# A change to a kernel

A Trainium2 kernel in raw Bass. Each change is traced through the code before it is run; then its result is given, and at the end why.

## The inputs

From the reference program:

~~~python
D_MODEL = 1024
BATCH = 1
SEQ = 256
DEPTH = 1
RET_HEADS = 8
RET_DK = 64
RET_DV = 128
RET_CHUNK = 128
ROPE_BASE = 10000.0
SB_HEADS = 8
SB_DH = 64
SB_BLOCK = 128
PEER_HEADS = 8
N_KEYS = 128
N_EXPERTS = N_KEYS * N_KEYS
PEER_TOPK = 16
PEER_DKEY = 256
PEER_CHUNK = 128
EPS = 1e-6
RET_QK = RET_HEADS * RET_DK
RET_V = RET_HEADS * RET_DV
SB_W = SB_HEADS * SB_DH
IN_SIZES = (RET_QK, RET_QK, RET_V, RET_V, SB_W, SB_W, SB_W, D_MODEL, D_MODEL)
IN_WIDTH = sum(IN_SIZES)
DEPTH_2 = 2
CHUNK = 64
N_MIXERS = 2
N_A_LAYERS = (DEPTH_2 + 1) // 2
N_B_LAYERS = DEPTH_2 // 2
SGU_CHUNK = 2 * CHUNK
SGU_HALF = D_MODEL
SGU_GROUPS = 16
SGU_GROUP_DIM = SGU_HALF // SGU_GROUPS
RWKV_HEAD_DIM = 64
RWKV_HEADS = D_MODEL // RWKV_HEAD_DIM
DECAY_LORA = 64
AAA_LORA = 64
GATE_LORA = 160
GN_EPS = 64e-5
N_SHIFT_MIX = 6
FFN_DIM = 2816
CONV_WIDTH = 3
RMS_EPS = 1e-6
_drawn_inputs = setup_inputs
def setup_inputs(seed=0):
    out = dict(first_inputs(seed))
    for name, value in second_inputs(seed + 1).items():
        if name != "x":
            out[name + "_2"] = value
    return out
def setup_inputs(seed=0):
    import zlib
    import numpy as np
    out = dict(_drawn_inputs(seed))
    spreads = {}
    factors = {'ret_k_norm': 2.995,
     'ret_group_norm': 2.78,
     'sb_q_norm': 3.978,
     'sb_k_norm': 4.257,
     'sgu_b_in_2': 3.666,
     'sgu_g_v_2': 5.213,
     'rwkv_w1_2': 8.0,
     'rwkv_w2_2': 8.0,
     'rwkv_a0_2': 3.331,
     'rwkv_a1_2': 8.0,
     'rwkv_a2_2': 8.0,
     'rwkv_k_k_2': 3.266,
     'rwkv_ln_w_2': 3.01,
     'rwkv_ln_b_2': 7.784,
     'ffn_conv_b_2': 3.216}
    for name, (base, spread) in spreads.items():
        noise = np.random.default_rng([zlib.crc32(name.encode()), seed]).standard_normal(out[name].shape)
        drawn = base * np.exp(spread * noise) if base else spread * noise
        out[name] = __import__('jax').numpy.asarray(drawn.astype(out[name].dtype))
    for name, factor in factors.items():
        out[name] = (out[name] * factor).astype(out[name].dtype)
    return out
~~~

## The kernel

This version passes the check below. Parts that the changes do not touch are left out, as marked.

~~~python
import numpy as np
import concourse.bass as bass
from concourse import mybir
P = 128
D = 1024
KT = D // P
SEQ = 256
TC = SEQ // P
HEADS = 8
DK = 64
DV = 128
N_KEYS = 128
TOPK = 16
SLOTS = HEADS * TOPK
F = 2816
FBLOCKS = F // 256
RCH = 64
NRC = SEQ // RCH
PAIRS = 8
# ... lines 20 to 34 left out
CONST_AT = {}
# ... lines 36 to 62 left out
SPLIT_UNITS = [n for n in range(N_UNITS) if n not in WHOLE_UNITS]
HOST_ORDER = ("WIN", "BRET", "BSB", "WOUT", "WQ", "SV", "SU", "WS", "SOUT", "R", "K", "LORA1", "LORA2", "V", "GATE1", "GATE2", "WO")
IN_RING = {}
# ... lines 66 to 68 left out
SLOT_OF = [n % RAW_SLOTS if n < UNIT_AT["LORA1"] else (n - UNIT_AT["LORA1"]) % RAW_SLOTS for n in range(N_UNITS)]
BEFORE = [max([m for m in range(n) if SLOT_OF[m] == SLOT_OF[n]], default=None) for n in range(N_UNITS)]
N_WIN = 13
ROWS_RING = 8
# ... lines 73 to 76 left out
        self.at = {}
# ... lines 78 to 82 left out
        while self.next in self.held:
# ... lines 84 to 87 left out
        self.at[name] = (b, self.uses[b], self.fills[b])
        self.uses[b] += 1
        return self.at[name]
class Steps:
    def __init__(self, eng, sem):
        self.eng, self.sem, self.n = eng, sem, 0
    def mark(self, ins):
        ins.then_inc(self.sem, 1)
        self.n += 1
    def sync(self):
        self.eng.wait_ge(self.sem, self.n)
# ... lines 99 to 101 left out
def build(nc, d_x, d_const, d_param, d_rows, d_ring, d_k12, d_u, d_v, d_up, d_down, d_brow, d_final, d_out, upto=99):
    plan = BankPlan()
    sems = {}
    def S(name):
        if name not in sems:
            sems[name] = nc.alloc_semaphore(name)
        return sems[name]
    base = (nc.sbuf_base + 31) // 32 * 32
    total = (nc.sbuf_base + nc.sbuf_bytes_remaining - base) // 4
    def view(name, at, shape, dt=F32):
        return nc.alloc_sbuf_tensor_at(name, [P] + list(shape), dt, offset=base + 4 * at)
    at = 0
    def keep(name, shape, dt=F32):
        nonlocal at
# ... lines 116 to 118 left out
        t = view(name, at, shape, dt)
        at += n
# ... lines 121 to 123 left out
    K12_AT = at
# ... lines 125 to 127 left out
    XN_AT = at - TC * D
    XT = keep("XT", [KT, SEQ])
    XT_AT = at - KT * SEQ
    QK_GAIN_AT = at
    qk_gain = keep("qk_gain", [4, DK])
    stat = keep("stat", [512])
    EXTRA_AT = at
    at += 1536
    RING_AT = at
# ... lines 137 to 147 left out
    def C(name):
        a, w = CONST_AT[name]
        return const[:, a:a + w]
# ... lines 151 to 155 left out
    ident = C("ident")
    decay = C("decay").rearrange("p (h i) -> p h i", h=HEADS)
    cos, sin = (C(n).rearrange("p (c f) -> p c f", c=TC) for n in ("cos", "sin"))
# ... lines 159 to 171 left out
    assert a + 2048 <= total
# ... lines 173 to 181 left out
    oh = view("oh", a, [2, SLOTS, TOPK])
    a += 4096
    sc = view("sc", a, [TC, 16, N_KEYS])
    a += 4096
    cand = view("cand", a, [TC, HEADS, TOPK, TOPK])
    a += 4096
    top_v = view("top_v", a, [TC, 16, TOPK])
    a += 512
    top_i = view("top_i", a, [TC, 16, TOPK], U32)
    a += 512
    best = view("best", a, [TC, HEADS, TOPK])
    a += 256
    pos = view("pos", a, [TC, SLOTS], U32)
    a += 256
    pos12 = view("pos12", a, [2, TC, SLOTS], U32)
    a += 512
    pos12f = view("pos12f", a, [2, TC, SLOTS])
    a += 512
    pick = view("pick", a, [3, TC, SLOTS])
# ... lines 201 to 207 stand in the diff
    rows_at = [U_AT + D * i for i in range(ROWS_RING - 1)] + [EXTRA_AT]
    assert U_AT + D * (ROWS_RING - 1) <= total
    rows_raw = [view(f"rows_raw{i}", w, [D]) for i, w in enumerate(rows_at)]
    rows_lo = [view(f"rows_lo{i}", w, [D], F32R) for i, w in enumerate(rows_at)]
    rows_hi = [view(f"rows_hi{i}", XN_AT + D * i, [D], F32R) for i in range(2)]
    rows_hi_f = [t[:, :].bitcast(F32) for t in rows_hi]
# ... lines 214 to 220 stand in the diff
    pickT = [view("keys1T", QK_GAIN_AT, [SEQ]), keys2_weightT[:, 0, :], keys2_weightT[:, 1, :]]
    ROWS_AT = CONST_AT["cos"][0]
    MASKS_AT = CONST_AT["up_to"][0]
    onehot1 = view("onehot1", ROWS_AT, [4, N_KEYS])
# ... lines 225 to 231 stand in the diff
    b_v = view("b_v", BROW_AT, [D])
    b_s = view("b_s", BROW_AT + 1024, [8, P])
    ln_w = view("ln_w", BROW_AT + 2048, [PAIRS, DK])
    ln_b = view("ln_b", BROW_AT + 2560, [PAIRS, DK])
    uT = view("uT", ARENA_AT, [KT, SEQ])
# ... lines 237 to 247 left out
    xf_lo, xf_hi = x_lo, xu_hi
# ... lines 249 to 251 left out
    assert first_slots == [[2, 3], [0, 1]]
# ... lines 253 to 304 left out
    assert COMPACT_AT + 3 * P <= MASKS_AT
    ident_c = view("ident_c", CONST_AT["iota"][0], [DK])
# ... lines 307 to 325 left out
    PS = [nc.alloc_psum_tensor(f"bank{b}", [P, 512], F32) for b in range(8)]
# ... lines 327 to 340 left out
    def wait_drained(eng, name):
        b, k, _ = plan.at[name]
        eng.wait_ge(drained[b], k + 1)
    def drain(name, ins):
        ins.then_inc(drained[plan.at[name][0]], 1)
# ... lines 346 to 377 left out
    def bc(ap, shape):
        return ap.to_broadcast([P] + list(shape))
    with nc.Block() as block:
        @block.tensor
        def _(pe):
# ... lines 383 to 388 left out
            def full(name, ins):
                ins.then_inc(filled[plan.at[name][0]], 1)
# ... lines 391 to 393 left out
            def parts(n, kt):
                h = SPLIT_UNITS.index(n)
                hi, lo = (w[:, :].rearrange("p (k n) -> p k n", k=kt) for w in (hi_tile(h), unit_lo[SLOT_OF[n]]))
                return hi, lo, lambda: pe.wait_ge(S("unit_hi_ready"), h + 1), lambda: pe.wait_ge(S("unit_lo_ready"), h + 1)
# ... lines 398 to 414 left out
            def rows_first(name, n, x_hi_, x_lo_, i, groups):
# ... lines 416 to 418 left out
                for g, group in enumerate(groups):
                    units = [parts(n + half, 4) for half in group]
                    for c in range(TC):
                        if c and g == 0 and i:
                            transposes_of_tokens(i, c)
                        for half, (hi, _, wait_hi, _) in zip(group, units):
# ... lines 425 to 438 left out
                for half, (_, lo, _, wait_lo) in lows:
# ... lines 440 to 451 left out
            def rows(name, n, j, x_hi_, x_lo_, halves=2, arrived=None, tokens_last=False, between=None):
                outs = [fill((name, j, c)) for c in range(TC)]
                for half in range(halves):
                    hi, lo, wait_hi, wait_lo = parts(n + half, 4)
# ... lines 456 to 491 left out
            def cols(name, n, b, x_hi_, x_lo_, arrived=None):
                hi, lo, wait_hi, wait_lo = parts(n, KT)
# ... lines 494 to 564 left out
            def stick_sums(half):
                pe.wait_ge(S("softplus_ready"), half + 1)
                for h in range(4):
                    o = fill(("cum", 4 * half + h))
                    mm(o[:, 0:256], C("from_on"), SP[:, h, 0:256], start=True, stop=False)
                    mm(o[:, 128:256], C("ones"), SP[:, h, 256:384], start=False, stop=True)
                    full(("cum", 4 * half + h), mm(o[:, 256:384], C("from_on"), SP[:, h, 256:384], start=True, stop=True))
# ... lines 572 to 597 left out
            for j in range(N_WIN):
# ... lines 599 to 611 left out
                if 8 <= j <= 11:
                    ret_values(2 * j - 16)
                    ret_values(2 * j - 15)
                    plan.hold([("ry", h) for h in range(max(0, 2 * j - 18), 2 * j - 14)])
                if j == N_WIN - 1:
                    plan.hold([("proj", j, c) for c in range(TC)])
# ... lines 618 to 620 left out
                if 8 <= j <= 11:
                    plan.hold([("ry", 2 * j - 16), ("ry", 2 * j - 15)])
# ... lines 623 to 634 left out
            plan.hold([])
# ... lines 636 to 646 left out
            first_cols("pq", UNIT_AT["WQ"], xu_hi, x_lo, 1)
            for b in range(2, 8):
                cols("pq", UNIT_AT["WQ"] + b, b, xu_hi, x_lo)
            pe.wait_ge(S("k12_loaded"), 16)
            plan.next = 0
            for g in range(4):
                for b in (2 * g, 2 * g + 1):
                    wait_drained(pe, ("pq", b))
                for c in range(TC):
                    o = fill(("ps", c, g))
                    for j in range(4):
# ... lines 658 to 664 stand in the diff
                else:
                    pe.wait_ge(S("hidden_used"), t - 3)
# ... lines 667 to 680 stand in the diff
                    hidden(i * ROWS_RING + q, q, first)
            hidden_round(0, True)
            with pe.Fori(1, PICK_ROUND) as i:
                hidden_round(i)
            plan.next = 4
            for c in range(TC):
                pe.wait_ge(S("pick_ready"), c + 1)
                o = fill(("pk", c))
                for j in range(3):
                    t = nc.tensor.transpose(o[:, j * P:(j + 1) * P], pick[:, j, c, :], ident)
                full(("pk", c), t)
            for i in range(PICK_ROUND, HALF_ROUND):
                hidden_round(i)
            def gate_group(group, q):
                pe.wait_ge(S("onehots_ready"), group + 1)
                for j in range(4):
                    t = mm(PS[6 + q % 2][:, j * N_KEYS:(j + 1) * N_KEYS], onehot2[:, j, :], onehot1[:, j, :], start=True, stop=True)
                t.then_inc(S("gates_filled"), 1)
            for b in (6, 7):
# ... lines 700 to 710 stand in the diff
                return
            out_bank = lambda c, h: PS[4 + 2 * c + h][:, :]
            half_rows = lambda w, h: w[:, h * 512:(h + 1) * 512]
            tokens = lambda w, c: w[:, c * P:(c + 1) * P]
            whole_tile = [(c, h) for c in range(TC) for h in range(2)]
            def output(t, q, places=whole_tile, first=False, last=False):
                pe.wait_ge(S("a_hi_ready"), t + 1)
                for c, h in places:
                    mm(out_bank(c, h), tokens(a_hi[q % 2], c), half_rows(rows_hi[q % 2], h), start=first, stop=False, skip_group_check=True)
                pe.wait_ge(S("a_lo_ready"), t + 1)
                for c, h in places:
                    mm(out_bank(c, h), tokens(a_lo[q % 2], c), half_rows(rows_hi[q % 2], h), start=False, stop=False, skip_group_check=True)
                pe.wait_ge(S("v_lo_ready"), t + 1)
                for c, h in places:
                    m = mm(out_bank(c, h), tokens(a_hi[q % 2], c), half_rows(rows_lo[q], h), start=False, stop=last, skip_group_check=True)
# ... lines 726 to 728 left out
            pe.wait_ge(S("gates_applied"), GROUPS)
# ... lines 730 to 741 left out
            plan.next = 0
# ... lines 743 to 767 left out
            def cols_by_parts(name, n, b, x_hi_, x_lo_, hi_arrived, lo_arrived):
                hi, lo, wait_hi, wait_lo = parts(n, KT)
# ... lines 770 to 773 left out
                for k in range(KT):
                    hi_arrived(k)
                    for m in range(2):
                        mm(out_(m), tile(hi, k, m), x_hi_[:, k, :], start=k == 0 and m == 0, stop=False, skip_group_check=True)
                wait_lo()
                for k in range(KT):
                    for m in range(2):
                        mm(out_(m), tile(lo, k, m), x_hi_[:, k, :], start=False, stop=False, skip_group_check=True)
                for k in range(KT):
                    lo_arrived(k)
                    for m in range(2):
                        t = mm(out_(m), tile(hi, k, m), x_lo_[:, k, :], start=False, stop=k == KT - 1, skip_group_check=True)
                full((name, b), t)
                release_when_filled(n, (name, b))
            def feed_forward(l):
                plan.held = {0, 1, 2, 3} | {plan.at[("wo2" if l else "so", 1, c)][0] for c in range(TC)}
                transposes_of_norm(3 + 2 * l)
                plan.held = set()
                turned = {plan.at[("xt", 3 + 2 * l, b)][0] for b in range(4)}
                for b in set(range(8)) - turned:
                    pe.wait_ge(drained[b], plan.uses[b])
# ... lines 795 to 814 left out
                def up(n, s, before):
                    for v in range(2):
                        pe.wait_ge(S(f"up_hi{v}_ready"), n + (base_ + 1))
                        for m in range(2):
                            j = 2 * v + m
                            o = PS[j]
                            pe.wait_ge(S("up_used"), before * 4 + (4 * base_ + j + 1))
                            tile = lambda w, k: w[s][v][:, k, m * P:(m + 1) * P]
                            lo = up_lo[l]
# ... lines 824 to 1093 left out
            def out_rows(j, c):
                o = fill(("wo2", j, c))
                for half in range(2):
                    n = UNIT_AT["WO"] + 2 * j + half
                    hi, lo, wait_hi, wait_lo = parts(n, 4)
# ... lines 1099 to 1127 left out
        def _(sp):
            def load(n, free=False):
                if BEFORE[n] is not None and not free:
                    wait_released(sp, BEFORE[n])
                raw, src = unit_raw[SLOT_OF[n]], d_ring[IN_RING[n]]
                if n == UNIT_AT["LORA1"]:
                    for i in range(2):
                        sp.dma_start(lora1[:, 0, :, i, :], src[:, 512 * i:512 * i + 512].rearrange("p (k n) -> p k n", k=KT)).then_inc(raw_loaded[SLOT_OF[n]], 16)
                elif n == UNIT_AT["LORA2"]:
                    for i in range(2):
                        sp.dma_start(raw[DK * i:DK * i + DK, 0:D], src[0:DK, D * i:D * i + D]).then_inc(raw_loaded[SLOT_OF[n]], 16)
                else:
                    sp.dma_start(raw[:, :], src).then_inc(raw_loaded[SLOT_OF[n]], 16)
# ... lines 1141 to 1156 left out
            if upto >= 3:
# ... lines 1158 to 1162 left out
                with sp.Fori(1, N_KEYS // ROWS_RING) as i:
                    for q in range(ROWS_RING):
                        sp.wait_ge(S("hidden_filled"), i * ROWS_RING + (q + 1 - ROWS_RING))
                        sp.dma_start(rows_raw[q][:, :], d_u[i * ROWS_RING + q]).then_inc(S(f"u{q}_loaded"), 16)
            if upto >= 4:
                for q in range(ROWS_RING):
                    sp.wait_ge(S("hidden_filled"), N_KEYS - ROWS_RING + q + 1)
# ... lines 1170 to 1177 left out
                for n in range(RAW_SLOTS):
                    if upto >= 5 and n == 0:
                        sp.wait_ge(S("gates_applied"), GROUPS)
                        sp.dma_start(const[:, MASKS_AT:], d_const[:, MASKS_AT:]).then_inc(S("masks_loaded"), 16)
                    if upto >= 5:
                        sp.wait_ge(S("rows_used"), HALF_TILES)
# ... lines 1184 to 1193 left out
            def feed_loads(l):
# ... lines 1195 to 1204 left out
                before = UNIT_AT["WO" if l else "SOUT"]
# ... lines 1206 to 1208 left out
                wait_released(sp, before)
# ... lines 1210 to 1224 left out
            if upto >= 7:
# ... lines 1226 to 1237 left out
                for c in range(NRC):
                    for par in range(2):
                        src = vtok[RCH * (c % 2):RCH * (c % 2) + RCH, c // 2, :].rearrange("p (m q v) -> p m q v", m=PAIRS, q=2)[:, :, par, :]
                        sp.dma_start(vst[RCH * par:RCH * par + RCH, c, :, :], src).then_inc(S("vst_loaded"), 16)
# ... lines 1242 to 1265 left out
        def _(act):
# ... lines 1267 to 1290 left out
            def norm_split(i, gain, banks=range(4)):
                hi = xu_hi if i in (1, 3, 5) else x_hi
# ... lines 1293 to 1298 left out
            def units_ahead(last):
                while made[0] <= last:
# ... lines 1301 to 1308 left out
                    A(hi_tile(h)[:, :], unit_raw[SLOT_OF[n]][:, :], ACT.Copy).then_inc(S("unit_hi_ready"), 1)
            def copy(name, dst):
                o = wait_filled(act, name)
                drain(name, A(dst, o[:, :], ACT.Copy))
# ... lines 1313 to 1316 left out
            A(unit_hi[0][:, 0:1024], unit_raw[0][:, 0:1024], ACT.Copy).then_inc(S("first_half_hi_ready"), 1)
            wait_loaded(act, 0)
            A(unit_hi[0][:, 1024:], unit_raw[0][:, 1024:], ACT.Copy).then_inc(S("unit_hi_ready"), 1)
# ... lines 1320 to 1328 left out
            def rows_squared(p):
                for n in range(2):
                    h = 2 * p + n
                    act.wait_ge(S("ret_centred"), h + 1)
                    o = PS[plan.at[("ry", h)][0]]
# ... lines 1334 to 1341 left out
            for j in range(N_WIN):
# ... lines 1343 to 1380 left out
                if j in (8, 10):
                    act.wait_ge(S("minus_abs_ready"), (j - 6) // 2)
                    step(A(SP[:, :, :], SP[:, :, :], ACT.Exp))
                    A(SP[:, :, :], SP[:, :, :], ACT.Ln, bias=C("ones")[:, 0:1]).then_inc(S("ln_ready"), 1)
# ... lines 1385 to 1404 left out
            for b in range(8):
                units_ahead(min(UNIT_AT["WQ"] + 3 + b, UNIT_AT["SV"] - 1))
                if b % 2:
                    copy(("pq", b), qT[:, 2 * b:2 * b + 2, :])
            for g in range(4):
# ... lines 1410 to 1435 stand in the diff
            for c in range(TC):
# ... lines 1437 to 1453 stand in the diff
            half_round(HALF_ROUND, True)
            with act.Fori(HALF_ROUND + 1, N_KEYS // ROWS_RING) as i:
                half_round(i)
            hidden_lo_part(N_KEYS - 2, ROWS_RING - 2)
            hidden_gelu_of_sum(N_KEYS - 2, ROWS_RING - 2)
            hidden_lo_part(N_KEYS - 1, ROWS_RING - 1)
            if upto < 4:
                return
            def output_round(i, first=False):
                for q in range(ROWS_RING):
# ... lines 1464 to 1467 left out
                    A(rows_hi[q % 2][:, :], rows_raw[q][:, :], ACT.Copy).then_inc(S("v_hi_ready"), 1)
                    if first and q == 0:
                        act.wait_ge(S("gates_applied"), GROUPS)
                        act.wait_ge(S("hidden_filled"), N_KEYS)
                    A(a_hi[q % 2][:, :], table[:, t, :], ACT.Copy).then_inc(S("a_hi_ready"), 1)
                    if first and q == 0:
                        hidden_gelu_of_sum(N_KEYS - 1, ROWS_RING - 1)
                    if first and q == 2:
                        act.wait_ge(S("hidden_in_table"), N_KEYS - HALF_TILES)
# ... lines 1477 to 1488 left out
            for j in range(2):
                units_ahead(UNIT_AT["SV"] + 4 + 2 * j)
                for c in range(TC):
                    wait_drained(act, ("sv", j, c))
                    step.mark(A(vv[:, c, j * 512:(j + 1) * 512], vv[:, c, j * 512:(j + 1) * 512], ACT.Gelu))
# ... lines 1494 to 1505 left out
            for b in range(4):
# ... lines 1507 to 1509 left out
                A(y_hi[:, 2 * b:2 * b + 2, :], PS[plan.at[("sp", b)][0]][:, :], ACT.Copy).then_inc(S("y_hi_ready"), 1)
# ... lines 1511 to 1514 left out
            def feed_forward(l):
                base_ = FBLOCKS * l
                at_ = PARAM_AT[f"conv{l}"]
                before = (16 * 6 * l, 16 * 5 * l)
                def hi_up(n, s, turn, half=None):
                    for v in range(2) if half is None else (half,):
                        act.wait_ge(S(f"up{s}{v}_loaded"), turn + (before[s] + 16))
                        A(whole(up_hi[s][v]), whole(up_raw[l][s][v]), ACT.Copy).then_inc(S(f"up_hi{v}_ready"), 1)
                def hi_down(n, s, turn):
                    act.wait_ge(S(f"down{s}_loaded"), turn + (before[s] + 16))
                    A(whole(down_hi[s]), whole(down_raw[s]), ACT.Copy).then_inc(S("down_hi_ready"), 1)
                def block_(n, s, first):
                    if not first:
                        act.wait_ge(S("h_raw_ready"), n + (base_ - 1))
                    for j in range(4):
                        act.wait_ge(S("up_filled"), n * 4 + (4 * base_ + j + 1))
                        A(acc[:, s, j, :], PS[j][:, 0:SEQ], ACT.Copy).then_inc(S("tap2_ready"), 1)
                        act.wait_ge(S("z_added"), n * 4 + (4 * base_ + j + 1))
                        tap = lambda k: param[:, bass.ds(n * 16 + (at_ + 4 * j + k), 1)]
                        A(acc[:, s, j, :], PS[j][:, SEQ:], ACT.Identity, scale=tap(2), bias=tap(3)).then_inc(S("tap2_ready"), 1)
# ... lines 1535 to 1537 left out
                    A(whole(h_hi[s]), whole(h_raw[s]), ACT.Copy).then_inc(S("h_hi_ready"), 1)
# ... lines 1539 to 1569 left out
            for b in range(4):
                o = wait_filled(act, ("xt", 4, b))
                A(XT[:, 2 * b:2 * b + 2, :], o[:, :].rearrange("p (m t) -> p m t", m=2), ACT.Copy).then_inc(S("xt_copied"), 1)
            def mix_hi_of(name):
                _, x, _ = mixes[MIX.index(name)]
                for k in range(KT):
                    act.wait_ge(S("mix_ready"), KT * MIX.index(name) + k + 1)
                    A(splits[name][0][:, k, :], x[:, k, :], ACT.Copy, scale=col("norm_mix1", k)).then_inc(S("mx_hi_ready"), 1)
# ... lines 1578 to 1581 left out
            drain(("lora1",), A(lora[64:128, 0, :], o[64:128, 0:SEQ], ACT.Copy))
# ... lines 1583 to 1667 left out
            def bonus_sums(c):
                o = wait_filled(act, ("bo", c))
                drain(("bo", c), A(bonus[:, c, :], o[:, 0:PAIRS], ACT.Copy))
# ... lines 1671 to 1702 left out
            def yg_hi_of(th):
                for b in range(2):
                    act.wait_ge(S("yg_ready"), 2 * th + b + 1)
                    o = PS[plan.at[("yt", th, b)][0]]
                    A(yg_hi[:, 4 * b:4 * b + 4, th * P:(th + 1) * P], o[:, :].rearrange("p (j t) -> p j t", j=4), ACT.Copy).then_inc(S("yg_hi_ready"), 1)
# ... lines 1708 to 1717 left out
        def _(ve):
# ... lines 1719 to 1755 left out
            def lo_of(name, dst, hi, gain=None):
                o = wait_filled(ve, name)
                ve.wait_ge(S("turned_hi"), hi_made[name])
                for m in range(2):
                    src = o[:, m * SEQ:(m + 1) * SEQ]
# ... lines 1761 to 1766 left out
            def norm_split(i, gain, x_lo_):
                hi = xu_hi if i in (1, 3, 5) else x_hi
# ... lines 1769 to 1788 left out
            def head_norm(s):
# ... lines 1790 to 1796 left out
                x = [wait_filled(ve, ("proj", j, c))[:, :].rearrange("p (h d) -> p h d", h=HEADS) for c in range(TC)]
# ... lines 1798 to 1853 left out
            def stick_weights(half):
# ... lines 1855 to 1858 left out
                V.tensor_copy(stat[:, 480:481], C("ones")[:, 0:1]).then_inc(S("stick_log_ready"), 1)
# ... lines 1860 to 1862 left out
            def centred(p):
                sums = lambda h: stat[:, 384 + 2 * h:386 + 2 * h]
                rows_of = lambda h: wait_filled(ve, ("ry", h))[:, 0:SEQ].rearrange("p (c e) -> p c e", c=TC)
                for h in (2 * p, 2 * p + 1):
                    step.mark(V.tensor_reduce(sums(h), rows_of(h), AX, ALU.add))
                step.sync()
                for h in (2 * p, 2 * p + 1):
                    y = rows_of(h)
                    V.scalar_tensor_tensor(y, bc(sums(h).unsqueeze(2), [TC, DV]), -1.0 / DV, y, ALU.mult, ALU.add).then_inc(S("ret_centred"), 1)
# ... lines 1872 to 1932 left out
            if upto < 3:
                return
            norm_split(1, "norm_ffn", x_lo)
            for b in range(0, 8, 2):
                copy(("pq", b), qT[:, 2 * b:2 * b + 2, :].rearrange("p m t -> p (m t)"))
# ... lines 1938 to 1963 stand in the diff
                    for g in range(4):
                        wait_drained(ve, ("ps", n, g))
                step.mark(V.tensor_copy(index_bank, top_i[:, c, :, :]))
                step.mark(V.tensor_copy(first_iota, C("iota")[:, 0:TOPK]))
                v4 = top_v[:, c, :, :].rearrange("p (h j) k -> p h j k", j=2)
# ... lines 1969 to 1976 stand in the diff
                V.tensor_tensor(g4, best[:, c, :, :], bc(best[:, c, :, 0:1], [HEADS, TOPK]), ALU.subtract).then_inc(S("margin_ready"), 1)
                step(V.tensor_copy(pos12f[:, :, c, :], pos12[:, :, c, :]))
                i4 = index_bank.rearrange("p (h j) k -> p h j k", j=2)
                wait_filled(ve, ("ps", TC - 1, 3))
# ... lines 1981 to 2010 stand in the diff
                of = lambda j, q: pickT[j][:, bass.ds(n * 4 + q, 1)]
# ... lines 2012 to 2024 stand in the diff
                if first or second:
                    ve.wait_ge(S("hidden_used"), HALF_TILES)
                else:
                    ve.wait_ge(S("hidden_in_table"), n - 1)
                h = table[:, :, bass.ds(n * 4, 4)]
# ... lines 2030 to 2038 stand in the diff
                for q in range(ROWS_RING):
# ... lines 2040 to 2046 stand in the diff
                for q in range(ROWS_RING):
                    ve.wait_ge(S("v_hi_ready"), i * ROWS_RING + (q + 1))
                    V.tensor_tensor(rows_lo[q][:, :], rows_raw[q][:, :], rows_hi_f[q % 2], ALU.subtract).then_inc(S("v_lo_ready"), 1)
            def add_open_banks(sem, turn, ready, count):
                def add(c, h):
# ... lines 2052 to 2054 left out
                    V.tensor_tensor(x, PS[4 + 2 * c + h][:, :], x, ALU.add).then_inc(S(sem), 1)
# ... lines 2056 to 2068 left out
            V.tensor_tensor(ws[:, :, :], unit_raw[SLOT_OF[UNIT_AT["WS"]]][:, :].rearrange("p (g t) -> p g t", g=16), bc(C("up_to").unsqueeze(1), [16, P]), ALU.mult).then_inc(S("ws_ready"), 1)
# ... lines 2070 to 2077 left out
            def y_lo_of(b):
                ve.wait_ge(S("y_hi_ready"), b + 1)
                drain(("sp", b), V.tensor_tensor(y_lo[:, 2 * b:2 * b + 2, :], PS[plan.at[("sp", b)][0]][:, :],
                                                 y_hi[:, 2 * b:2 * b + 2, :].bitcast(F32), ALU.subtract))
            for b in range(4):
                o = wait_filled(ve, ("sp", b))
                for m in range(2):
                    n = 2 * b + m
                    y = o[:, m * SEQ:(m + 1) * SEQ].rearrange("p (c t) -> p c t", c=TC)
                    step.mark(V.scalar_tensor_tensor(y, y, col("g_v", n), bc(b_s[:, n, :].unsqueeze(1), [TC, P]), ALU.mult, ALU.add))
# ... lines 2088 to 2096 left out
            def feed_forward(l):
# ... lines 2098 to 2102 left out
                def block_(n, s, first):
                    tap = lambda j, k: param[:, bass.ds(n * 16 + (at_ + 4 * j + k), 1)]
                    for j in range(4):
                        z = PS[j][:, SEQ:]
# ... lines 2107 to 2156 left out
            def mix_lo_of(name):
                hi, lo = splits[name]
                _, x, _ = mixes[MIX.index(name)]
                for k in range(KT):
                    ve.wait_ge(S("mx_hi_ready"), KT * SPLIT.index(name) + k + 1)
                    V.scalar_tensor_tensor(lo[:, k, :], x[:, k, :], col("norm_mix1", k), hi[:, k, :].bitcast(F32), ALU.mult, ALU.subtract).then_inc(S("mx_lo_ready"), 1)
# ... lines 2163 to 2171 left out
            flat = lambda t: t[:, :, :].rearrange("p m t -> p (m t)")
            V.tensor_tensor_scan(flat(clT), starts[:, :], flat(sgT), 0.0, ALU.mult, ALU.add).then_inc(S("cl_ready"), 1)
            wait_filled(ve, ("k", 3))
            mixed("V")
            for b in range(4):
                ve.wait_ge(S("mix_ready"), KT * len(mixes))
                drain(("xt", 4, b), V.tensor_copy(stat[:, 482 + b:483 + b], C("ones")[:, 0:1]))
# ... lines 2179 to 2200 left out
            V.tensor_copy(stat[:, 481:482], C("ones")[:, 0:1]).then_inc(S("chunks_ready"), 1)
# ... lines 2202 to 2206 left out
            def step_state(c):
                o = eight(wait_filled(ve, ("ds", c)))
                step(V.tensor_tensor(o, o, st[c % 2][:, :, :], ALU.add))
                drain(("ds", c), V.tensor_tensor(st[(c + 1) % 2][:, :, :], o, bc(dec_end[:, :, c:c + 1], [PAIRS, DK]), ALU.mult))
# ... lines 2211 to 2228 left out
            def masked(c, name, dst, mask):
                o = wait_filled(ve, (name, c))
                drain((name, c), V.tensor_tensor(dst[:, :, :], eight(o), bc(mask[:, :].unsqueeze(1), [PAIRS, DK]), ALU.mult))
# ... lines 2232 to 2319 left out
            drain(("y_", c), V.tensor_tensor(ys[:, c, :, :], o, bc(each(64, c).unsqueeze(2), [PAIRS, DK]), ALU.subtract))
# ... lines 2321 to 2333 left out
        def _(g):
# ... lines 2335 to 2347 left out
            def unit_lo_piece(n, i, pieces):
                w = slice(i * UNIT_W // pieces, (i + 1) * UNIT_W // pieces)
                hi = hi_tile(SPLIT_UNITS.index(n))[:, w].bitcast(F32)
# ... lines 2351 to 2362 left out
            def hidden_into_table(m, groups):
                g.wait_ge(S("hidden_used"), m + (HALF_TILES + 1))
# ... lines 2365 to 2382 left out
            def activations_lo(i, q):
                g.wait_ge(S("a_hi_ready"), i * ROWS_RING + (q + 1))
                nc.gpsimd.tensor_tensor(a_lo[q % 2][:, :], table[:, i * ROWS_RING + q, :], a_hi_f[q % 2], ALU.subtract).then_inc(S("a_lo_ready"), 1)
# ... lines 2386 to 2437 left out
            TT(lora1[:, 1, :, :, :], lora1[:, 0, :, :, :], bc(lora_mix.unsqueeze(3), [KT, 2, DK]), ALU.mult).then_inc(S("lora1_scaled"), 1)
            g.wait_ge(S("lora1_scaled"), 1)
            TT(lora1[:, 0, :, :, :], lora1[:, 0, :, :, :], bc(gain.unsqueeze(2).unsqueeze(3), [KT, 2, DK]), ALU.mult).then_inc(S("lora1_scaled"), 1)
            nc.gpsimd.memset(lora[:, 3, :], 0.0).then_inc(S("lora_zeroed"), 1)
            g.wait_ge(S("masks_loaded"), 16)
            for dst, name in compact:
                nc.gpsimd.tensor_tensor(dst, C(name)[:, 0:DK], C(name)[:, DK:P], ALU.add).then_inc(S("compact_ready"), 1)
# ... lines 2445 to 2467 left out
            def first_sum(c):
                for b in range(2):
                    wait_drained(g, ("x", c, b))
                TT(m_inv[c][:, :, :], rb_x[c][:, :, 1, :], bc(ident_c[:, :].unsqueeze(1), [PAIRS, DK]), ALU.add).then_inc(S("r1_ready"), 1)
# ... lines 2472 to 2482 left out
def _constants():
    out = np.zeros((P, CONST_W), np.float32)
    def put(name, a):
        at, w = CONST_AT[name]
# ... lines 2487 to 2511 left out
def _layout(inputs):
    f = {k: np.asarray(v) for k, v in inputs.items()}
    z = np.float32
    def tiles(w, width=512):
# ... lines 2516 to 2523 left out
    for unit, n, at in ((lora1, "rwkv_w1_2", 0), (lora1, "rwkv_a1_2", 512), (gate1, "rwkv_g1_2", 0)):
# ... lines 2525 to 2553 left out
    wide = lambda a: np.broadcast_to(a.reshape(1, -1), (P, a.size))
# ... lines 2555 to 2576 left out
~~~

## The check

Each version is built for the chip and then run in the instruction-level simulator with its race detector on. The run must end, and the outputs must be finite and agree with the reference within bounds. A version can fail by a data race, a semaphore race, a deadlock, NaN or inf, wrong values, a read of memory that it has not written, or a refusal by the build. The simulator fills memory that was never written with NaN and refuses most reads of bytes that still belong to an earlier tile.

## Change 1, to the kernel above

~~~diff
--- before.py
+++ after.py
@@ -201,7 +201,8 @@
     a += 768
     HALF_TILES = N_KEYS // 2
     HALF_ROUND = HALF_TILES // ROWS_RING
-    EXP_ROUND, PICK_ROUND = 5, 6
+    EXP_ROUND, PICK_ROUND = 6, 7
+    SUM_PERIOD, OP_COST = 2320, 130
     table = view("table", RING_AT, [N_KEYS, SEQ])
     U_AT = RING_AT + N_KEYS * SEQ
     assert RING_AT + HALF_TILES * SEQ == ARENA_AT and a <= U_AT
@@ -214,7 +215,8 @@
     x_lo_hi = view("x_lo_hi", DECAY_AT, [2, XT_AT - DECAY_AT], F32R)
     x_lo, xu_hi = (x_lo_hi[:, n, 0:KT * SEQ].rearrange("p (k t) -> p k t", k=KT) for n in range(2))
     x_both = lambda k: x_lo_hi[:, :, k * SEQ:(k + 1) * SEQ]
-    hidden_lo = view("hidden_lo", K12_AT, [SEQ])
+    hidden_lo = [view(f"hidden_lo{n}", (K12_AT, a, a + SEQ, a + 2 * SEQ)[n], [SEQ]) for n in range(4)]
+    assert a + 3 * SEQ <= U_AT
     hidden_act = view("hidden_act", U_AT + D * (ROWS_RING - 1), [SEQ])
     assert U_AT + D * (ROWS_RING - 1) + SEQ <= total
     keys2_weightT = view("keys2_weightT", EXTRA_AT + D, [2, SEQ])
@@ -225,7 +227,7 @@
     onehot2 = view("onehot2", ROWS_AT + 4 * N_KEYS, [4, N_KEYS])
     assert ROWS_AT + 2 * 4 * N_KEYS <= CONST_W
     GROUPS = SEQ // 4
-    assert GROUPS == HALF_TILES and HALF_ROUND == PICK_ROUND + 2 == EXP_ROUND + 3
+    assert GROUPS == HALF_TILES and HALF_ROUND == PICK_ROUND + 1 == EXP_ROUND + 2
     a_hi = [view(f"a_hi{i}", XT_AT + SEQ * i, [SEQ], F32R) for i in range(2)]
     a_hi_f = [t[:, :].bitcast(F32) for t in a_hi]
     a_lo = [view(f"a_lo{i}", XT_AT + 512 + SEQ * i, [SEQ], F32R) for i in range(2)]
@@ -658,7 +660,7 @@
                         m = 4 * g + j
                         t = mm(o[:, j * P:(j + 1) * P], qT[:, m, c * P:(c + 1) * P], k12[:, m % 2, :], start=True, stop=True)
                     full(("ps", c, g), t)
-            def hidden(t, q, first, wide=False):
+            def hidden(t, q, first):
                 o = PS[q % 4]
                 if first and q < 4:
                     pe.wait_ge(drained[q], plan.uses[q])
@@ -667,14 +669,10 @@
                 pe.wait_ge(S("u_hi_ready"), t + 1)
                 hi, lo = (w.rearrange("p (k e) -> p k e", k=KT) for w in (rows_hi[q % 2][:, :], rows_lo[q][:, :]))
                 for k in range(KT):
-                    if wide:
-                        mm(o[:, :], hi[:, k, :], x_both(k), start=k == 0, stop=False, skip_group_check=True)
-                    else:
-                        mm(o[:, SEQ:], hi[:, k, :], xu_hi[:, k, :], start=k == 0, stop=False)
-                        mm(o[:, SEQ:], hi[:, k, :], x_lo[:, k, :], start=False, stop=False)
+                    mm(o[:, :], hi[:, k, :], x_both(k), start=k == 0, stop=False, skip_group_check=True)
                 pe.wait_ge(S("u_lo_ready"), t + 1)
                 for k in range(KT):
-                    m = mm(o[:, SEQ:], lo[:, k, :], xu_hi[:, k, :], start=False, stop=k == KT - 1, skip_group_check=wide)
+                    m = mm(o[:, SEQ:], lo[:, k, :], xu_hi[:, k, :], start=False, stop=k == KT - 1, skip_group_check=True)
                 m.then_inc(S("hidden_filled"), 1)
             def hidden_round(i, first=False):
                 for q in range(ROWS_RING):
@@ -700,11 +698,11 @@
                 pe.wait_ge(drained[b], plan.uses[b])
             for q in range(ROWS_RING):
                 gate_group(q, q)
-                hidden(HALF_TILES + q, q, False, wide=True)
+                hidden(HALF_TILES + q, q, False)
             with pe.Fori(HALF_ROUND + 1, N_KEYS // ROWS_RING) as i:
                 for q in range(ROWS_RING):
                     gate_group(i * ROWS_RING + (q - HALF_TILES), q)
-                    hidden(i * ROWS_RING + q, q, False, wide=True)
+                    hidden(i * ROWS_RING + q, q, False)
             for c in range(TC):
                 wait_drained(pe, ("pk", c))
             if upto < 4:
@@ -1410,26 +1408,30 @@
                 for c in range(TC):
                     copy(("ps", c, g), sc[:, c, 4 * g:4 * g + 4, :])
             def hidden_gelu(t, q):
+                act.wait_ge(S("hidden_added"), t + 1)
+                A(table[:, t, :], PS[q % 4][:, SEQ:], ACT.Gelu_apprx_tanh).then_inc(S("hidden_used"), 1)
+            def hidden_lo_part(t, q, buffers=1):
                 act.wait_ge(S("hidden_filled"), t + 1)
-                A(table[:, t, :], PS[q % 4][:, SEQ:], ACT.Gelu_apprx_tanh).then_inc(S("hidden_used"), 1)
-            def hidden_lo_part(t, q):
-                act.wait_ge(S("hidden_filled"), t + 1)
-                A(hidden_lo[:, :], PS[q % 4][:, 0:SEQ], ACT.Copy).then_inc(S("hidden_lo_ready"), 1)
+                act.wait_ge(S("hidden_added"), t - (buffers - 1))
+                A(hidden_lo[q % buffers][:, :], PS[q % 4][:, 0:SEQ], ACT.Copy).then_inc(S("hidden_lo_ready"), 1)
             def hidden_gelu_of_sum(t, q, first=False):
-                act.wait_ge(S("hidden_added"), t - (HALF_TILES - 1))
+                act.wait_ge(S("hidden_added"), t + 1)
                 if not first:
                     act.wait_ge(S("hidden_in_table"), t - HALF_TILES)
                 A(hidden_act[:, :], PS[q % 4][:, SEQ:], ACT.Gelu_apprx_tanh).then_inc(S("hidden_used"), 1)
-            def hidden_round(i, first=False):
+            def hidden_round(i, first=False, buffers=4):
                 for q in range(ROWS_RING):
                     t = i * ROWS_RING + q
-                    early = first and q < 2
-                    if not early:
+                    if not (first and q < 2):
                         act.wait_ge(S("hidden_filled"), t - 1)
+                        if first and q < 5:
+                            A(hidden_lo[q - 2][:, :], PS[q - 2][:, 0:SEQ], ACT.Copy).then_inc(S("hidden_lo_ready"), 1)
+                        else:
+                            hidden_lo_part(t - 2, (q - 2) % ROWS_RING, buffers)
                     act.wait_ge(S(f"u{q}_loaded"), i * 16 + 16)
                     A(rows_hi[q % 2][:, :], rows_raw[q][:, :], ACT.Copy).then_inc(S("u_hi_ready"), 1)
-                    if not early:
-                        hidden_gelu(t - 2, (q - 2) % ROWS_RING)
+                    if not (first and q < 3):
+                        hidden_gelu(t - 3, (q - 3) % ROWS_RING)
             hidden_round(0, True)
             with act.Fori(1, EXP_ROUND) as i:
                 hidden_round(i)
@@ -1437,17 +1439,18 @@
                 act.wait_ge(S("margin_ready"), c + 1)
                 A(pick[:, 2, c, :], pick[:, 2, c, :], ACT.Exp).then_inc(S("margin_exp"), 1)
             with act.Fori(EXP_ROUND, HALF_ROUND) as i:
-                hidden_round(i)
+                hidden_round(i, buffers=1)
             def half_round(i, first=False):
                 for q in range(ROWS_RING):
                     t = i * ROWS_RING + q
-                    narrow = first and q < 2
+                    before = first and q < 2
                     act.wait_ge(S("hidden_filled"), t - 1)
-                    if not narrow:
-                        hidden_lo_part(t - 2, (q - 2) % ROWS_RING)
+                    hidden_lo_part(t - 2, (q - 2) % ROWS_RING)
                     act.wait_ge(S(f"u{q}_loaded"), i * 16 + 16)
                     A(rows_hi[q % 2][:, :], rows_raw[q][:, :], ACT.Copy).then_inc(S("u_hi_ready"), 1)
-                    if narrow:
+                    if before:
+                        if q == 0:
+                            hidden_gelu(t - 3, (q - 3) % ROWS_RING)
                         hidden_gelu(t - 2, (q - 2) % ROWS_RING)
                     else:
                         hidden_gelu_of_sum(t - 2, (q - 2) % ROWS_RING, first and q == 2)
@@ -1938,26 +1941,48 @@
             index_bank = PS[7][:, 0:16 * TOPK].rearrange("p (m k) -> p m k", m=16)
             first_iota = PS[6][:, 0:TOPK]
             first_scores = PS[6][:, P:2 * P].rearrange("p (h k) -> p h k", h=HEADS)
-            def top16(n, src, val, idx):
+            sums_done, spent = [0], [-3000]
+            def hidden_sum(t, buffer=0):
+                ve.wait_ge(S("hidden_lo_ready"), t + 1)
+                o = PS[t % 4][:, SEQ:]
+                V.tensor_tensor(o, o, hidden_lo[buffer][:, :], ALU.add).then_inc(S("hidden_added"), 1)
+            def next_sum():
+                t = sums_done[0]
+                sums_done[0] += 1
+                hidden_sum(t, t % 4 if t < EXP_ROUND * ROWS_RING - 2 else 0)
+            def sums_beside(columns):
+                spent[0] += columns + OP_COST
+                while spent[0] >= SUM_PERIOD:
+                    spent[0] -= SUM_PERIOD
+                    next_sum()
+            def sums_before(t):
+                while sums_done[0] < t:
+                    next_sum()
+            def top16(n, width, src, val, idx):
                 for m in range(n):
                     step.mark(V.max(val(m)[:, 0:8], src(m)))
+                    sums_beside(width)
                 step.sync()
                 for m in range(n):
                     step.mark(V.max_index(idx(m)[:, 0:8], val(m)[:, 0:8], src(m)))
+                    sums_beside(width)
                 step.sync()
                 for m in range(n):
                     step.mark(V.match_replace(src(m), val(m)[:, 0:8], src(m), KNOCKED_OUT))
+                    sums_beside(width)
                 step.sync()
                 for m in range(n):
                     step.mark(V.max(val(m)[:, 8:16], src(m)))
+                    sums_beside(width)
                 step.sync()
                 for m in range(n):
                     step.mark(V.max_index(idx(m)[:, 8:16], val(m)[:, 8:16], src(m)))
+                    sums_beside(width)
                 step.sync()
             for c in range(TC):
                 for g in range(4):
                     wait_drained(ve, ("ps", c, g))
-                top16(16, lambda m: sc[:, c, m, :], lambda m: top_v[:, c, m, :], lambda m: top_i[:, c, m, :])
+                top16(16, N_KEYS, lambda m: sc[:, c, m, :], lambda m: top_v[:, c, m, :], lambda m: top_i[:, c, m, :])
                 if c:
                     step.sync()
                 for n in range(TC):
@@ -1969,8 +1994,9 @@
                 step(V.tensor_copy(first_scores, v4[:, :, 0, :]))
                 step(V.tensor_tensor(cand[:, c, :, :, :], bc(first_scores.unsqueeze(3), [HEADS, TOPK, TOPK]),
                                      bc(v4[:, :, 1, :].unsqueeze(2), [HEADS, TOPK, TOPK]), ALU.add))
+                sums_beside(2048 + 700)
                 flat = lambda h: cand[:, c, h, :, :].rearrange("p a b -> p (a b)")
-                top16(HEADS, flat, lambda h: best[:, c, h, :], lambda h: pos[:, c, h * TOPK:(h + 1) * TOPK])
+                top16(HEADS, TOPK * TOPK, flat, lambda h: best[:, c, h, :], lambda h: pos[:, c, h * TOPK:(h + 1) * TOPK])
                 step.mark(V.tensor_scalar(pos12[:, 0, c, :], pos[:, c, :], 4, None, ALU.logical_shift_right))
                 step(V.tensor_scalar(pos12[:, 1, c, :], pos[:, c, :], TOPK - 1, None, ALU.bitwise_and))
                 g4 = pick[:, 2, c, :].rearrange("p (h k) -> p h k", h=HEADS)
@@ -1981,30 +2007,43 @@
                 for j in range(2):
                     step.mark(V.tensor_tensor(oh[:, j, :, :], bc(pos12f[:, j, c, :].unsqueeze(2), [SLOTS, TOPK]),
                                               bc(first_iota.unsqueeze(1), [SLOTS, TOPK]), ALU.is_equal))
+                    sums_beside(2048 + (1 - j) * 900)
                 step.sync()
                 for j in range(2):
                     o4 = oh[:, j, :, :].rearrange("p (h k) a -> p h k a", h=HEADS)
                     step.mark(V.tensor_tensor(o4, o4, bc(i4[:, :, j, :].unsqueeze(2), [HEADS, TOPK, TOPK]), ALU.mult))
+                    sums_beside(2048)
                 step.sync()
                 for j in range(2):
                     step.mark(V.tensor_reduce(pick[:, j, c, :], oh[:, j, :, :], AX, ALU.add))
+                    sums_beside(2048)
                 step.sync()
+            ones_bank = PS[6]
+            step(V.tensor_copy(ones_bank[:, :], bc(C("ones")[:, 0:1], [512])))
+            wait_drained(ve, ("ps", TC - 1, 3))
+            for n in range(HALF_TILES, N_KEYS, 4):
+                if n == N_KEYS - 4:
+                    sums_before(EXP_ROUND * ROWS_RING)
+                step.mark(V.tensor_copy(table[:, n:n + 4, :].rearrange("p (a b) t -> p a (b t)", a=2), bc(ones_bank[:, :].unsqueeze(1), [2, 512])))
+                sums_beside(1024)
+            step.sync()
+            sums_before(EXP_ROUND * ROWS_RING)
             for c in range(TC):
                 g4 = pick[:, 2, c, :].rearrange("p (h k) -> p h k", h=HEADS)
                 ve.wait_ge(S("margin_exp"), c + 1)
                 step(V.tensor_reduce(stat[:, 448:456], g4, AX, ALU.add))
                 step(V.reciprocal(stat[:, 464:472], stat[:, 448:456]))
                 V.tensor_tensor(g4, g4, bc(stat[:, 464:472].unsqueeze(2), [HEADS, TOPK]), ALU.mult).then_inc(S("pick_ready"), 1)
+            sums_before(PICK_ROUND * ROWS_RING)
             for c in range(TC):
                 o = wait_filled(ve, ("pk", c))
                 for j in range(2):
                     step.mark(V.tensor_copy(pickT[j][:, c * P:(c + 1) * P], o[:, j * P:(j + 1) * P]))
                 drain(("pk", c), V.tensor_copy(pickT[2][:, c * P:(c + 1) * P], o[:, 2 * P:3 * P]))
-            iota_bank, ones_bank = (PS[plan.at[("pk", c)][0]] for c in range(TC))
+            iota_bank = PS[plan.at[("pk", 0)][0]]
             step.sync()
             wait_drained(ve, ("pk", TC - 1))
-            step.mark(V.tensor_copy(iota_bank[:, 0:N_KEYS], C("iota")))
-            step(V.tensor_copy(ones_bank[:, :], bc(C("ones")[:, 0:1], [512])))
+            step(V.tensor_copy(iota_bank[:, 0:N_KEYS], C("iota")))
             def one_hots(n):
                 V.tensor_tensor(onehot1[:, :, :], bc(iota_bank[:, 0:N_KEYS].unsqueeze(1), [4, N_KEYS]),
                                 bc(pickT[0][:, bass.ds(n * 4, 4)].unsqueeze(2), [4, N_KEYS]), ALU.is_equal)
@@ -2012,13 +2051,13 @@
                 for q in range(4):
                     t = V.tensor_scalar(onehot2[:, q, :], iota_bank[:, 0:N_KEYS], of(1, q), of(2, q), ALU.is_equal, ALU.mult)
                 t.then_inc(S("onehots_ready"), 1)
-            def hidden_sum(m, q):
-                ve.wait_ge(S("hidden_lo_ready"), m + 1)
+            def hidden_sum_of(t, q):
+                ve.wait_ge(S("hidden_lo_ready"), t + 1)
                 o = PS[q % 4][:, SEQ:]
-                V.tensor_tensor(o, o, hidden_lo[:, :], ALU.add).then_inc(S("hidden_added"), 1)
+                V.tensor_tensor(o, o, hidden_lo[0][:, :], ALU.add).then_inc(S("hidden_added"), 1)
             def gates_into_table(n, q, first=False, second=False, last=False):
                 if not first:
-                    hidden_sum(n - 1, (q - 1) % ROWS_RING)
+                    hidden_sum_of(n + (HALF_TILES - 1), (q - 1) % ROWS_RING)
                 ve.wait_ge(S("gates_filled"), n + 1)
                 if not last:
                     one_hots(n + 1)
@@ -2030,9 +2069,7 @@
                 V.tensor_tensor(h, PS[6 + q % 2][:, :].rearrange("p (q n) -> p n q", q=4), h, ALU.mult).then_inc(S("gates_applied"), 1)
                 ve.wait_ge(S("gates_applied"), n + 1)
             one_hots(0)
-            for n in range(HALF_TILES, N_KEYS, 4):
-                step.mark(V.tensor_copy(table[:, n:n + 4, :].rearrange("p (a b) t -> p a (b t)", a=2), bc(ones_bank[:, :].unsqueeze(1), [2, 512])))
-            step.sync()
+            sums_before(HALF_TILES)
             for q in range(ROWS_RING):
                 gates_into_table(q, q, first=q == 0, second=q == 1)
             with ve.Fori(1, GROUPS // ROWS_RING - 1) as i:
@@ -2040,7 +2077,7 @@
                     gates_into_table(i * ROWS_RING + q, q)
             for q in range(ROWS_RING):
                 gates_into_table(GROUPS - ROWS_RING + q, q, last=q == ROWS_RING - 1)
-            hidden_sum(N_KEYS - HALF_TILES - 1, ROWS_RING - 1)
+            hidden_sum_of(N_KEYS - 1, ROWS_RING - 1)
             if upto < 4:
                 return
             with ve.Fori(0, N_KEYS // ROWS_RING) as i:
~~~

### Trace

1. The diff, in order.
 - EXP_ROUND and PICK_ROUND become 6 and 7; SUM_PERIOD and OP_COST are new.
 - `hidden_lo` becomes four buffers: K12_AT, a, a+256, a+512.
 - PE: `hidden` is always wide, so banks 0-3 use both halves in every round.
 - ACT: lo copies for tiles 0-63 too, and gelu moves to t-3 behind `hidden_added`.
 - VE: sums are woven into the top-16 work.
 - VE: the ones fill of table tiles 64-127 moves ahead of the `margin_exp` wait, with PS[6] as `ones_bank`.
 - VE: `hidden_sum_of` counts tiles from 0.

2. Constants. HALF_ROUND is 64/8 = 8, and 8 == 7+1 == 6+2, so the assertion holds.

3. Placement of the new buffers. The listed scratch is oh 4096, sc 4096, cand 4096, top_v 512, top_i 512, best 256, pos 256, pos12 512, pos12f 512, pick 768, which totals 15616 words. U_AT is RING_AT + 32768 and ARENA_AT is RING_AT + 16384. The line that sets `a` before `oh` is left out. Starting at ARENA_AT, `a` ends at ARENA_AT + 15616, and `a + 3 * SEQ` equals U_AT exactly, so the assertion holds with equality. The three buffers are then table tiles 125, 126 and 127.

4. Could the scratch lie elsewhere? `a <= U_AT` rules out the space above. Below RING_AT it would need 15616 words. The table (32768), seven rows (7168) and `hidden_act` (256) take 40192 of about 53248 words (208 KiB usable on the Trainium skill's SBUF page), leaving about 13056 for everything else, so it does not fit. The lower table half is written by gelu from tile 0 while the scratch is live. The scratch therefore sits in the upper half, tiles 64-127, as the `ARENA_AT` assertion suggests.

5. lo buffers in round 0. At q=2, 3, 4 ACT copies tiles 0, 1, 2 into buffers 0, 1, 2 after `hidden_filled` >= t-1. At q=5, tile 3 waits `hidden_added` >= 0. At t=20, tile 18 goes to buffer 2 after added >= 15, meaning tile 14, its previous user, is summed. VE reads `hidden_lo[t % 4]` for t < 46. Tile 46 (ACT round 6, buffers=1) uses buffer 0 after added >= 46, and VE's choice for t=46 is buffer 0 also. The two sides agree.

6. Banks 0-3. PE at tile t waits `hidden_used` >= t-3. ACT gelus tile t-4 at its step t-1, after `hidden_added`. VE sums after `hidden_lo_ready` t+1, which follows PE's filling and ACT's copy. The accesses to one bank form a chain PE, ACT, VE, ACT, PE, so no collision appears. The start flag clears the whole bank, and the later `xu_hi` terms on the upper half accumulate onto set bits, so the sums are right.

7. Can VE ask for a sum that ACT makes only after `margin_ready`? Before that wait ACT copies up to tile 45, so at most 46 sums may precede margin_ready 2.
 - Each first top16 costs 80 × 258 = 20640; cand costs 2878; the second top16 costs 40 × 386 = 15440; the oh part costs 3078 + 5 × 2178 = 13968.
 - c=0 gives 52926. c=1 up to the margin gives 38958. Less 3000 the total is 88884, and divided by 2320 that is 38 sums.
 - 38 is below 46, so this deadlock does not occur.

8. After c=1's oh part the total is 102852, or 44 sums. The fill adds 16 × 1154 and ends at 121316, or 52 sums. These need `hidden_lo_ready` up to 52. PE fills tiles 0-55 before its `pick_ready` wait, and ACT proceeds after Exp since both margins are ready. No cycle. `sums_before(56)` needs ACT's step 57, which needs hidden_filled 56, available. It comes after `pick_ready`, so PE is also free.

9. Handover at half_round. t=64 copies tile 62 after added >= 62, then gelus 61 and 62; t=65 handles 63. VE does 56-63 in `sums_before(HALF_TILES)`, and `hidden_sum_of(n + 63)` begins at n=1 with tile 64. Counts match.

10. The moved fill and what it overwrites. `table[:, n:n + 4, :]` for n = 64 to 124 covers the entire scratch. sc, cand, oh, top_v and the rest are finished, with `step.sync()` after the last reductions. `hidden_lo` 1-3 in block 124 is guarded by `sums_before(48)`; 48 sums are in fact already done by then. What of `pick`? It occupies [a - 768, a), offsets 14848 to 15616 from ARENA_AT: pick[0] is tile 122, pick[1] tile 123, pick[2] tile 124.

11. Who reads `pick` after the fill? `V.tensor_reduce(stat[:, 448:456], g4, ...)` reads pick[2]; `V.tensor_tensor(g4, g4, ...)` rewrites it; and PE's `nc.tensor.transpose(..., pick[:, j, c, :], ident)` reads all three after `pick_ready`. All of these come after the fill's `step.sync()`. Previously the fill stood after `one_hots(0)`, when pickT already held the copies. Now blocks n=120 and n=124 replace picks 0 and 1 and the exponentials by 1.0, and nothing rewrites pick[0] or pick[1].

12. Is it a race first? ACT's Exp touches pick[2] (tile 124, block 124). Before that block VE has consumed `hidden_lo_ready` for tile 47, which ACT issues after both Exps on its strict FIFO queue, and VE waited on it. So Exp is ordered before the overwrite; the PE read follows `pick_ready`. The accesses are ordered and the contents are wrong.

13. Effect. The sum of 16 ones is 16, so every weight is 1/16, and both key indices are 1 in every slot. All 128 picks of each token then name one expert. Also pick[2] leaves 1/16 in tile 124 where ones are expected. All values are finite.

14. `ones_bank` as PS[6]: `first_scores` and `first_iota` are finished, and gate_group writes bank 6 only after `onehots_ready`, which follows the fill. This closes.

15. Weighing. Synchronisation of the sums holds, by the counts in steps 5 to 9. The certain fault is the early fill over the live `pick`, ordered on every schedule, so the run is expected to end with finite, wrong outputs. The left-out start of `a` is the remaining doubt, narrowed by step 4.

Verdict before the run: it gives wrong values (chance of passing: 8 in 100).

### Result

The version read memory that it had not written, or went out of bounds.

~~~text
RuntimeError: Attempt to read data for sbuf tensor pick_97 (id: 54) accessed memory that's potentially conflicting with
  - table_98 (line 112, 
~~~

## Trying a fix

Step 11 found it: blocks 120 and 124 of the early fill cover live picks. The message names that pair: `pick_97` is read, `table_98` conflicts; the message is cut after line 112. Only blocks from `pick` upward must wait until both transposes have filled their banks.

~~~diff
--- before.py
+++ after.py
@@ -204,4 +204,5 @@
     EXP_ROUND, PICK_ROUND = 6, 7
     SUM_PERIOD, OP_COST = 2320, 130
+    LATE_FILL = (a - 3 * TC * SLOTS - RING_AT) // SEQ // 4 * 4
     table = view("table", RING_AT, [N_KEYS, SEQ])
     U_AT = RING_AT + N_KEYS * SEQ
@@ -2022,7 +2023,5 @@
             step(V.tensor_copy(ones_bank[:, :], bc(C("ones")[:, 0:1], [512])))
             wait_drained(ve, ("ps", TC - 1, 3))
-            for n in range(HALF_TILES, N_KEYS, 4):
-                if n == N_KEYS - 4:
-                    sums_before(EXP_ROUND * ROWS_RING)
+            for n in range(HALF_TILES, LATE_FILL, 4):
                 step.mark(V.tensor_copy(table[:, n:n + 4, :].rearrange("p (a b) t -> p a (b t)", a=2), bc(ones_bank[:, :].unsqueeze(1), [2, 512])))
                 sums_beside(1024)
@@ -2045,4 +2044,7 @@
             wait_drained(ve, ("pk", TC - 1))
             step(V.tensor_copy(iota_bank[:, 0:N_KEYS], C("iota")))
+            for n in range(LATE_FILL, N_KEYS, 4):
+                step.mark(V.tensor_copy(table[:, n:n + 4, :].rearrange("p (a b) t -> p a (b t)", a=2), bc(ones_bank[:, :].unsqueeze(1), [2, 512])))
+            step.sync()
             def one_hots(n):
                 V.tensor_tensor(onehot1[:, :, :], bc(iota_bank[:, 0:N_KEYS].unsqueeze(1), [4, N_KEYS]),
~~~

The late blocks now follow both `pk` fills, so every read of `pick` is finished, and they precede `one_hots(0)`, so PS[6] still holds ones. With `LATE_FILL` likely 120, fourteen early blocks bring 51 sums, all obtainable before `pick_ready`; 56 sums precede the late fill, which frees the lo buffers. The remaining risk is a count in left-out code or a second fault in the later handover that the refused read hid. Chance of passing: 83 in 100.

The patched version passed the check.

The run confirms that the refused read is gone and the outputs agree; the patched version was not run on a chip. The patch cures the fault: `pick` stays intact until both transposes are done. With the scratch starting at `ARENA_AT`, which rests on a left-out line, it gives up the early place of two of the sixteen fill blocks and their `sums_beside(1024)` calls.

## Why change 1 failed

The deciding rule is the stated check, which refuses most reads of bytes that still belong to an earlier tile. The next printed read after the fill is `step(V.tensor_reduce(stat[:, 448:456], g4, AX, ALU.add))`, on `pick[:, 2]`. It is likely the refused instruction.

Before this change the same fill lines were safe because they stood after `one_hots(0)`, when the picks were already in `pickT`.

A chip would be harmed too (not run): with the scratch starting at `ARENA_AT`, the key indices and exponentials would all be 1.0.

The trace in hindsight. Steps 10 and 11 reached the right bytes and readers. Step 13 went wrong. It followed the ones into the weights and the picks and ended with "All values are finite", and step 15 then forecast wrong values. It assumed that the simulator lets a read through the name `pick` return what was written through the name `table`.

`pick` and `table` are separate `view` calls over the same words, so the run is refused at a read of `pick` after the `table` write, before any output is compared. The arithmetic of step 13 describes a chip (not run), not this run.

The counts of steps 7 and 8 hold on recounting: 38 sums before the second margin, 44 after the one-hot work, 52 after the full fill. The trace named no second fault, and the patched version passed without showing one.

To carry over. When a fill of a large buffer is moved earlier, map every smaller view over the same words to its tiles and list that view's remaining reads. In this simulator most reads under the old name, with no write under that name since the fill, are refused at once, so the forecast is usually the refused read rather than wrong values.
